# A change to a kernel

A Trainium2 kernel in raw Bass. Each change is traced through the code before it is run; then its result is given, and at the end why.

## The inputs

From the reference program:

~~~python
D_MODEL = 1024
BATCH = 1
SEQ = 512
DEPTH = 1
DA_HEADS = 8
DA_HEAD_DIM = 64
DA_V_DIM = 2 * DA_HEAD_DIM
DA_QK_WIDTH = DA_HEADS * 2 * DA_HEAD_DIM
DA_V_WIDTH = DA_HEADS * DA_V_DIM
DA_Q_BLOCK = 128
SSD_D_INNER = 2 * D_MODEL
SSD_HEAD_DIM = 64
SSD_HEADS = SSD_D_INNER // SSD_HEAD_DIM
SSD_GROUPS = 4
SSD_HEADS_PER_GROUP = SSD_HEADS // SSD_GROUPS
SSD_D_STATE = 128
SSD_BC_WIDTH = SSD_GROUPS * SSD_D_STATE
SSD_XBC_WIDTH = SSD_D_INNER + 2 * SSD_BC_WIDTH
SSD_CONV = 4
SSD_CHUNK = 256
DT_MIN = 0.001
DT_MAX = 0.1
N_BRANCHES = 2
IN_SPLITS = (DA_QK_WIDTH, DA_QK_WIDTH, DA_V_WIDTH, SSD_D_INNER, SSD_XBC_WIDTH, SSD_HEADS, N_BRANCHES * D_MODEL)
IN_WIDTH = sum(IN_SPLITS)
PEER_N_KEYS = 128
PEER_N_EXPERTS = PEER_N_KEYS * PEER_N_KEYS
PEER_HEADS = 8
PEER_TOPK = 16
PEER_QUERY_DIM = 256
PEER_HALF_DIM = PEER_QUERY_DIM // 2
PEER_TOKEN_BLOCK = 512
ALPHA = (2 * DEPTH) ** 0.25
BETA = (8 * DEPTH) ** -0.25
EPS = 1e-5
DEPTH_2 = 2
CHUNK = 64
N_MIXERS = 2
NEG = -1e30
def setup_inputs(seed=0):
    out = dict(first_inputs(seed))
    for name, value in second_inputs(seed + 1).items():
        if name != "x":
            out[name + "_2"] = value
    return out
def setup_inputs(seed=0):
    import zlib
    import numpy as np
    out = dict(_drawn_inputs(seed))
    spreads = {}
    factors = {'b_ada': 5.397,
     'conv_b': 8.0,
     'd_skip': 8.0,
     'ssd_norm_w': 6.539,
     'lambda_q1': 5.484,
     'lambda_k1': 8.0,
     'lambda_q2': 8.0,
     'lambda_k2': 8.0,
     'da_subln_w': 7.525,
     'rw_w2_2': 8.0,
     'rw_a0_2': 8.0,
     'rw_k_k_2': 8.0,
     'rw_k_a_2': 8.0,
     'rw_gn_w_2': 8.0,
     'rw_gn_b_2': 23.952,
     'ml_conv_b_2': 8.0,
     'ml_b_i_2': 64.0,
     'ml_hn_w_2': 8.0}
    for name, (base, spread) in spreads.items():
        noise = np.random.default_rng([zlib.crc32(name.encode()), seed]).standard_normal(out[name].shape)
        drawn = base * np.exp(spread * noise) if base else spread * noise
        out[name] = jnp.asarray(drawn.astype(out[name].dtype))
    for name, factor in factors.items():
        out[name] = (out[name] * factor).astype(out[name].dtype)
    return out
~~~

## The kernel

This version passes the check below. Parts that the changes do not touch are left out, as marked.

~~~python
from contextlib import ExitStack
import numpy as np
import concourse.bass as bass
from concourse import mybir
ALU = mybir.AluOpType
ACT = mybir.ActivationFunctionType
AX_X = mybir.AxisListType.X
F32 = mybir.dt.float32
F32R = mybir.dt.float32r
I32 = mybir.dt.int32
U32 = mybir.dt.uint32
P = 128
S = 512
D = 1024
KT = D // P
# ... lines 16 to 41 left out
class Chain:
# ... lines 43 to 47 left out
    def __call__(self, ins):
        ins.then_inc(self.sem, 1)
        self.n += 1
        self.eng.wait_ge(self.sem, self.n)
class Phase:
# ... lines 53 to 57 left out
    def sb(self, name, shape, dt=F32):
        return self.ctx.enter_context(self.nc.sbuf_tensor(f"{self.name}_{name}", shape, dt))
# ... lines 60 to 67 left out
    def __exit__(self, *a):
        if a[0] is None and self.sems:
# ... lines 70 to 86 left out
        last = nc.tensor.matmul(out, w[:, k], x[:, k], start=(k == 0), stop=(k == n - 1))
# ... lines 88 to 92 left out
        last = nc.tensor.matmul(out, w[1][:, k], x[0][:, k], start=False, stop=(k == n - 1))
# ... lines 94 to 237 left out
def ada_half_sums(nc, link, acc, part, w, csil, weighted):
    link(nc.vector.tensor_scalar(acc, w[:, 0], csil[:, 0:1], None, ALU.mult))
    for k in range(1, KT):
        ins = nc.vector.scalar_tensor_tensor(out=acc if k < KT - 1 else part, in0=w[:, k], scalar=csil[:, k:k + 1],
# ... lines 242 to 244 left out
        else:
            ins.then_inc(weighted, 1)
def ada_columns(nc, out, part, C):
    for n in range(HALF // P):
        last = nc.tensor.matmul(out[:, n:n + 1], part[:, n * P:(n + 1) * P], C.ones[:, 0:1], start=True, stop=True)
# ... lines 250 to 260 left out
    at = 48 * layer
# ... lines 262 to 265 left out
def square_columns(nc, out, sq, C, first, last):
    for tb in range(TB):
        ins = nc.tensor.matmul(out[:, tb:tb + 1], sq[:, tb * P:(tb + 1) * P], C.ones[:, 0:1], start=(first and tb == 0),
# ... lines 269 to 278 left out
def rms_spread(nc, C, out, row):
    for tb in range(TB):
        at = slice(tb * P, (tb + 1) * P)
        ins = nc.tensor.transpose(out[:, at], row[:, at], C.ident[:])
    return ins
def conv_silu_front(nc, dve, link, u, x, taps, bias, col):
    link(nc.vector.tensor_scalar(x, u[:, 0:S], taps(0, col), bias(col), ALU.mult, ALU.add))
    for n in range(1, 4):
        ins = nc.vector.scalar_tensor_tensor(out=x, in0=u[:, n:n + S], scalar=taps(n, col), in1=x,
# ... lines 288 to 293 left out
        self.order = order
        self.index = {(name, j): n for n, (name, j, _) in enumerate(order)}
        self.who = {(name, j): w for name, j, w in order}
        self.place, counts = {}, {}
# ... lines 298 to 317 left out
def branch_rounds():
    order = [("dt", 0, "v")]
    def add(n, *steps):
        order.extend((name, n, who) for name, who in steps)
# ... lines 322 to 375 left out
def branches_phase(nc, io, C, late):
    R = Rounds(branch_rounds())
# ... lines 378 to 380 left out
    SCALE = 0.125
    FIRST = {"q": T_Q, "k": T_K, "v": T_V, "x": T_XS, "z": T_Z, "B": T_B, "C": T_C, "m": T_GA}
    with Phase(nc, "br") as ph:
# ... lines 384 to 421 left out
        ea, at = flat[:, 0:20 * P], flat[:, 20 * P:30 * P]
        t0, t1, dt, cum, one = (yo[0:32, 0], yo[0:32, 1], yo[0:32, 2], yo[0:32, 3], sqb[0:32])
        def of(name, n):
            return bank[:, R.index[name, n] % BANKS]
# ... lines 426 to 436 left out
        with ph.block() as block:
            @block.sync
            def _(sp):
# ... lines 440 to 444 left out
                def store_attention(i):
                    sp.wait_ge(kept_v, R.place["ob", i])
# ... lines 447 to 451 left out
                def store_logits(n):
                    sp.wait_ge(kept_s, R.place["m", n])
# ... lines 454 to 499 left out
            def _(pe):
                stream = [0]
                def result(name, n):
                    pe.wait_ge(kept_s if R.who[name, n] == "s" else kept_v, R.place[name, n])
                def begin(name, n):
                    at_n = R.index[name, n]
                    if at_n >= BANKS:
                        result(*R.order[at_n - BANKS][:2])
                    return bank[:, at_n % BANKS]
# ... lines 509 to 524 left out
                def scores(p, qb):
                    n = (qb + 1) * P
                    if qb == 0:
                        result("k", p)
                    for j in range(2):
                        r = slice(64 * j, 64 * j + 64)
                        out = begin(f"s{qb}{j}", p)
                        nc.tensor.matmul(out[:, 0:n], q[r, p % 2, qb * P:n], k[r, p % 2, 0:n], start=True, stop=True
                                         ).then_inc(rounds, 1)
# ... lines 534 to 597 left out
                def dt_step(kk):
                    pe.wait_ge(modulated, kk + 1)
                    ins = nc.tensor.matmul(dt_out, wdt[:, kk], C.H[:, kk], start=(kk == 0), stop=(kk == KT - 1))
                    if kk == KT - 1:
                        ins.then_inc(rounds, 1)
# ... lines 603 to 671 left out
            def _(act):
                stream = [0]
                def keep(name, n, dst, func=ACT.Copy, part=slice(None), **kw):
                    act.wait_ge(rounds, R.index[name, n] + 1)
                    nc.scalar.activation(dst, of(name, n)[:, part], func, **kw).then_inc(kept_s, 1)
                def w_highs(t):
# ... lines 678 to 680 left out
                    if t >= SLOTS:
                        act.wait_ge(rounds, R.index[W[t - SLOTS]] + 1)
# ... lines 683 to 707 left out
                def silu(kind, n):
                    c = conv_number(kind, n)
                    act.wait_ge(conv_done, c + 1)
                    if kind == "x":
                        if n >= 4:
                            act.wait_ge(tile_done, n - 3)
                        dst = xs[:, n % 4]
                    else:
                        dst = bc[:, int(kind == "C")]
                    nc.scalar.activation(dst, pre[:, c % 2], ACT.Silu).then_inc(silu_done, 1)
                def exps(p, qb):
                    act.wait_ge(max_ready, 4 * p + qb + 1)
                    for j in range(2):
                        u_n = 2 * qb + j
                        nc.scalar.activation(probs(qb)[:, j], probs(qb)[:, j], ACT.Exp, bias=nb[:, u_n:u_n + 1],
                                             scale=SCALE, accum_out=sums[:, u_n:u_n + 1]).then_inc(soft, 1)
# ... lines 724 to 730 left out
                def square_tile(t):
# ... lines 732 to 735 left out
                    if m == 1 and g:
                        act.wait_ge(rounds, R.index["gb", g - 1] + 1)
# ... lines 738 to 740 left out
                def keep_output(p):
# ... lines 742 to 744 left out
                    act.wait_ge(kept_s, R.place["o", p])
# ... lines 746 to 758 left out
                for kk in range(KT):
                    act.wait_ge(modulated, kk + 1)
                    nc.scalar.activation(xh[:, kk], C.H[:, kk], ACT.Copy).then_inc(x_high, 1)
                w_highs(1)
                act.wait_ge(abs_ready, 1)
                nc.scalar.activation(t1, t1, ACT.Exp, scale=-1.0).then_inc(ln_ready, 1)
# ... lines 765 to 767 left out
                for i in range(BR_SLOTS + 1):
# ... lines 769 to 785 left out
                    if i == 0:
                        act.wait_ge(rounds, R.index["dtt", 0] + 1)
                        nc.scalar.activation(cumc[:], of("dtt", 0)[:, 0:P].rearrange("p (b n) -> p b n", n=32), ACT.Copy)
                        nc.scalar.activation(dtc[:], of("dtt", 0)[:, P:2 * P].rearrange("p (b n) -> p b n", n=32),
                                             ACT.Copy).then_inc(kept_s, 1)
# ... lines 791 to 829 left out
            def _(dve):
                link = Chain(dve, chain_s)
                tt, ts, stt = nc.vector.tensor_tensor, nc.vector.tensor_scalar, nc.vector.scalar_tensor_tensor
                def read(name, n):
                    dve.wait_ge(rounds, R.index[name, n] + 1)
                    return of(name, n)
                def kept(ins, name, n):
                    ins.then_inc(kept_v, 1)
                    dve.wait_ge(kept_v, R.place[name, n])
# ... lines 839 to 862 left out
                def conv(kind, n):
                    c = conv_number(kind, n)
                    dve.wait_ge(kept_s, R.place[kind, n])
# ... lines 866 to 886 left out
                def output_tile(t):
# ... lines 888 to 892 left out
                    dve.wait_ge(kept_s, R.place["z", t])
                    tt(yo[:, t % 4], x, zs[:, t % 4], ALU.mult).then_inc(tile_done, 1)
                def output_inverse(p):
                    dve.wait_ge(kept_s, R.place["os", p])
# ... lines 897 to 921 left out
                for kk in range(KT):
                    dve.wait_ge(x_high, kk + 1)
                    tt(xl[:, kk], C.H[:, kk], xh[:, kk], ALU.subtract).then_inc(x_low, 1)
# ... lines 925 to 935 left out
                for i in range(BR_SLOTS + 1):
# ... lines 937 to 957 left out
                    if cur:
                        conv("x", 2 * i)
                        if i == 0:
                            dve.wait_ge(kept_s, R.place["dtt", 0])
# ... lines 962 to 978 left out
    for sb in range(TB):
        last = nc.vector.tensor_scalar(e[:, cb_slice(sb)], rows[:, sb * P:S], col(sb), 0.0, ALU.subtract, ALU.min)
# ... lines 981 to 985 left out
def mix_phase(nc, io, C, late):
# ... lines 987 to 998 left out
    with Phase(nc, "mix") as ph:
# ... lines 1000 to 1021 left out
        def of(kind, i):
            return bank[:, number(kind, i) % BANKS]
        with ph.block() as block:
# ... lines 1025 to 1148 left out
            def _(dve):
# ... lines 1150 to 1164 left out
                def take(t):
# ... lines 1166 to 1170 left out
                    if kind == "a":
                        dve.wait_ge(opened, r + 1)
                        nc.vector.tensor_tensor(mix[:, i], gate[:, r % 2], of(kind, i), ALU.mult).then_inc(kept, 1)
# ... lines 1174 to 1290 left out
                def add(t):
                    dve.wait_ge(squared, t + 1)
                    if t >= 2:
                        dve.wait_ge(added, t - 1)
                    nc.vector.tensor_tensor(total[:], total[:], sq[:, t % 2], ALU.add).then_inc(added, 1)
# ... lines 1296 to 1312 left out
HEADS_PEER, TOPK = 8, 16
# ... lines 1314 to 1380 left out
def peer_phase(nc, io, C):
# ... lines 1382 to 1389 left out
    with Phase(nc, "peer") as ph:
# ... lines 1391 to 1423 left out
        index = ph.sb("index", [P, TB, 2, TOPK], U32)
# ... lines 1425 to 1427 left out
        place = ph.sb("place", [P, 3, TB, TOPK], U32)
# ... lines 1429 to 1490 left out
        with ph.block() as block:
# ... lines 1492 to 1592 left out
            def _(act):
# ... lines 1594 to 1638 left out
                nc.scalar.activation(deviation, banks[:, 7], ACT.Sqrt, scale=1.0 / D, bias=C.eps_ln[:]).then_inc(rooted, 1)
                w_highs(1)
                for k in range(KT):
                    act.wait_ge(scaled, k + 1)
                    nc.scalar.activation(xh[:, k], C.H[:, k], ACT.Identity, bias=ln[:, 1, k:k + 1]).then_inc(x_high, 1)
# ... lines 1644 to 1655 left out
                def deviate(n, tb):
# ... lines 1657 to 1660 left out
                    nc.scalar.activation(spread_x[:, tb:tb + 1], var_sum[:, tb:tb + 1], ACT.Sqrt, scale=1.0 / D,
                                         bias=C.eps_ln[:]).then_inc(rerooted, 1)
# ... lines 1663 to 1820 left out
            def _(dve):
# ... lines 1822 to 1826 left out
                for k in range(KT):
                    nc.vector.tensor_tensor(C.X[:, k], C.X[:, k], C.H[:, KT - 1], ALU.add).then_inc(centered, 1)
# ... lines 1829 to 1866 left out
                for i in range(HEADS_PEER):
# ... lines 1868 to 1870 left out
                    def next_dot():
                        place = next(places)
# ... lines 1873 to 1946 left out
                def add_row(j):
                    dve.wait_ge(v_loaded[j % V_RING], 16 * (j // V_RING + 1))
                    if j == 0:
                        dve.wait_ge(dotted, SLOTS_TOKEN)
                        ins = nc.vector.tensor_scalar(side_p, v_row(j), wside[:, j:j + 1], None, ALU.mult)
                    else:
                        dve.wait_ge(v_added, j)
                        ins = nc.vector.scalar_tensor_tensor(out=side_p, in0=v_row(j), scalar=wside[:, j:j + 1], in1=side_p,
                                                             op0=ALU.mult, op1=ALU.add)
                    ins.then_inc(v_added, 1)
# ... lines 1957 to 2044 left out
def swiglu_phase(nc, io, C, layer):
    with Phase(nc, f"ff{layer}") as ph:
# ... lines 2047 to 2075 left out
        def width(u):
# ... lines 2077 to 2083 left out
        with ph.block() as block:
            @block.sync
            def _(sp):
                for u in range(SLOTS, FF_UNITS):
                    sp.wait_ge(w_low, u - SLOTS + 1)
                    sp.dma_start(wf[:, u % SLOTS, 0:width(u)], source(u)).then_inc(loaded[u % SLOTS], 16)
# ... lines 2090 to 2163 left out
            def _(act):
# ... lines 2165 to 2193 left out
                def x_highs(k):
                    act.wait_ge(scaled, k + 1)
                    nc.scalar.activation(xh[:, k], tmp[:, k], ACT.Identity, bias=C.m(1 + layer, 3, k)).then_inc(x_high, 1)
# ... lines 2197 to 2244 left out
                def add(t):
                    dve.wait_ge(squared, t + 1)
                    if t >= 2:
                        dve.wait_ge(added, t - 1)
                    nc.vector.tensor_tensor(total, total, sq[:, t % 2], ALU.add).then_inc(added, 1)
# ... lines 2250 to 2286 left out
def rwkv_project_phase(nc, io, C, rkv, wl, al, gl, gl2):
# ... lines 2288 to 2293 left out
    with Phase(nc, "rwproj") as ph:
# ... lines 2295 to 2317 left out
        with ph.block() as block:
            @block.sync
            def _(sp):
# ... lines 2321 to 2336 left out
                for dst, src in ((w2, io["w2"]), (a2, io["a2"]), (g2, io["g2"][:, 0:P]), (g2b, io["g2"][:, P:160])):
                    sp.dma_start(dst, src.rearrange("a p n -> p a n")).then_inc(lora_loaded, 16)
# ... lines 2339 to 2346 left out
            def _(dve):
                def mix(dst, which, k):
                    return nc.vector.scalar_tensor_tensor(out=dst, in0=diff[:, k], scalar=C.v("mix", 8 * which + k),
                                                          in1=C.H[:, k], op0=ALU.mult, op1=ALU.add)
# ... lines 2351 to 2357 left out
                def scale(k):
# ... lines 2359 to 2362 left out
                scale(0)
                scale(1)
                for k in range(KT):
                    if k + 2 < KT:
                        scale(k + 2)
                    dve.wait_ge(h_made, k + 1)
                    nc.vector.tensor_tensor(diff[:, k, 1:S], C.H[:, k, 0:S - 1], C.H[:, k, 1:S], ALU.subtract)
                    nc.vector.tensor_scalar(diff[:, k, 0:1], C.H[:, k, 0:1], -1.0, None, ALU.mult).then_inc(diff_s, 1)
# ... lines 2371 to 2404 left out
            def _(pe):
# ... lines 2406 to 2410 left out
                for n, width in enumerate((64, 64, P)):
                    for k in range(KT):
                        pe.wait_ge(small_mixed, KT * n + k + 1)
                        last = nc.tensor.matmul(sacc[0:width, n], ws[:, k, at:at + width], small[n][:, k],
# ... lines 2415 to 2418 left out
                    at += width
# ... lines 2420 to 2446 left out
            def _(act):
# ... lines 2448 to 2463 left out
                for k in range(KT):
                    act.wait_ge(scaled, k + 1)
                    nc.scalar.activation(C.H[:, k], stage[:, k % STAGE], ACT.Identity, bias=C.m(1, 0, k)).then_inc(h_made, 1)
# ... lines 2467 to 2470 left out
                nc.scalar.activation(wl[:], sacc[0:64, 0], ACT.Tanh).then_inc(small_kept, 1)
# ... lines 2472 to 2497 left out
def rwkv_order():
    order = []
    def add(j, *steps):
        if 0 <= j < RW_PAIRS:
            order.extend((name, j, who) for name, who in steps)
# ... lines 2503 to 2532 left out
    return order
def rwkv_banks(order):
    first, owners, last, at = {}, {}, {}, 0
    for name, j, _ in order:
# ... lines 2537 to 2546 left out
def rwkv_heads_phase(nc, io, C, rkv, wl, al, gl, gl2):
    R = Rounds(rwkv_order())
    FIRST, OWNERS = rwkv_banks(R.order)
    HALVES = (slice(0, 64), slice(64, 128))
    HALF = S // 2
    with Phase(nc, "rw") as ph:
        names = ("out_loaded", "masks", "rounds", "kept_s", "kept_v", "squared", "exps", "decays", "inv_k", "at_bt",
                 "kt_made", "bh_kh", "rt_made", "rk_made", "levels", "g_ready", "given", "states", "chained",
                 "squares", "inv_v", "rows_k", "rows_v", "pair_done")
        (out_loaded, masks, rounds, kept_s, kept_v, squared, exps, decays, inv_k, at_bt, kt_made, bh_kh, rt_made,
# ... lines 2557 to 2589 left out
        def columns_of(name, h, c):
# ... lines 2591 to 2598 left out
            return slice(at, at + CHUNK)
# ... lines 2600 to 2609 left out
        def of(name, j):
            at = FIRST[name, j]
            return bank[:, at:at + 2, 0:HALF] if name in RW_PAIRED else bank[:, at]
# ... lines 2613 to 2620 left out
        with ph.block() as block:
            @block.sync
            def _(sp):
                sp.wait_ge(rounds, R.index["la", RW_PAIRS - 1] + 1)
# ... lines 2625 to 2628 left out
            def _(pe):
                issued = iter(R.order)
                def result(name, j):
                    pe.wait_ge(kept_s if R.who[name, j] == "s" else kept_v, R.place[name, j])
                def begin(name, j):
                    assert next(issued)[:2] == (name, j)
                    for owner in OWNERS[name, j]:
                        result(*owner)
                    return FIRST[name, j]
# ... lines 2638 to 2648 left out
                def turn(name, j, src):
                    out = bank[:, begin(name, j)]
                    for m in range(TB):
                        at = slice(m * P, (m + 1) * P)
                        last = nc.tensor.transpose(out[:, at], src[:, at], C.ident[:])
                    last.then_inc(rounds, 1)
                def turn_heads(name, j, src):
                    out = bank[:, begin(name, j)]
                    for c in range(CHUNKS):
                        for r in HALVES:
                            at = slice(c * CHUNK, (c + 1) * CHUNK)
# ... lines 2660 to 2732 left out
                def turned(i, n):
                    result(f"x{n}", i)
                    out = bank[:, begin(f"y{n}", i)]
                    for m in range(TB):
                        at = slice(m * P, (m + 1) * P)
# ... lines 2738 to 2851 left out
            def _(act):
                def keep(name, j, dst, func=ACT.Copy, part=None, **kw):
                    act.wait_ge(rounds, R.index[name, j] + 1)
                    src = of(name, j) if part is None else of(name, j)[:, part]
                    nc.scalar.activation(like(name, dst), src, func, **kw).then_inc(kept_s, 1)
                def square_keys(j):
                    nc.scalar.activation(buf("sq", j), k_of(j), ACT.Square, scale=C.v("k_k", j)).then_inc(squared, 1)
                def decay_rate(j):
                    keep("lw", j, buf("sgw", j), ACT.Sigmoid, bias=C.v("w0", j))
                def in_rate(j):
                    keep("la", j, buf("a", j), ACT.Sigmoid, bias=C.v("a0", j))
# ... lines 2863 to 2866 left out
                def key_norms(j):
                    keep("nk", j, norm[:, 0, j % 2], ACT.Sqrt, part=slice(0, 8))
                def decay_exps(j):
                    act.wait_ge(decays, j + 1)
                    for dst, src in ((wc[:, j % 3], chunked(buf("cum", j))[:, :, CHUNK - 1]), (buf("ce", j), buf("ce", j)),
                                     (buf("dc", j), buf("dc", j))):
                        nc.scalar.activation(dst, src, ACT.Exp, scale=DECAY).then_inc(exps, 1)
                def total_exps(j):
                    cum = buf("cum", j)
                    nc.scalar.activation(buf("sgw", j), cum, ACT.Exp, scale=-DECAY).then_inc(exps, 1)
                    act.wait_ge(exps, 5 * j + 4)
                    nc.scalar.activation(cum, cum, ACT.Exp, scale=DECAY).then_inc(exps, 1)
# ... lines 2879 to 2882 left out
                def keep_within(j):
                    act.wait_ge(rounds, R.index["yw", j] + 1)
                    nc.scalar.activation(by_parity(buf("y", j)), blocks_of(of("yw", j)), ACT.Copy).then_inc(kept_s, 1)
                def square_outputs(j):
                    act.wait_ge(kept_v, R.place["mu", j])
                    nc.scalar.activation(buf("x", j), buf("y", j), ACT.Square).then_inc(squares, 1)
                def output_spread(j):
                    keep("va", j, norm[:, 1, j % 2], ACT.Sqrt, part=slice(0, 8), scale=1.0 / CHUNK, bias=eps[:])
                def expand(made, j, which, dst, done):
                    act.wait_ge(made, j + 1)
                    nc.scalar.activation(dst.rearrange("p (n d) -> p n d", d=CHUNK),
# ... lines 2894 to 2897 left out
                for i, nxt, cur, prv, old in rwkv_rounds():
# ... lines 2899 to 2946 left out
                    if 0 <= i + 2 < RW_PAIRS:
                        if cur:
                            act.wait_ge(rounds, R.index["bo", i] + 1)
                        square_keys(i + 2)
            @block.gpsimd
            def _(pool):
                for i in range(RW_PAIRS):
                    pool.wait_ge(kept_v, R.place["at", i])
                    for n in range(1, 6):
                        if n > 2:
                            pool.wait_ge(rounds, R.index[f"q{n - 2}", i] + 1)
                        elif i:
                            pool.wait_ge(rounds, R.index[f"q{n + 3}", i - 1] + 1)
# ... lines 2960 to 2962 left out
            def _(dve):
# ... lines 2964 to 2966 left out
                def read(name, j):
                    dve.wait_ge(rounds, R.index[name, j] + 1)
                    return of(name, j)
                def kept(ins, name, j):
                    ins.then_inc(kept_v, 1)
                    dve.wait_ge(kept_v, R.place[name, j])
                def masked(name, j, dst, mask):
                    kept(tt(blocks(buf(dst, j)), blocks_of(read(name, j)), wide_blocks(mask), ALU.mult), name, j)
# ... lines 2975 to 2981 left out
                def decays_of(j):
                    dve.wait_ge(kept_s, R.place["lw", j])
# ... lines 2984 to 2988 left out
                def key_inverse(j):
                    dve.wait_ge(kept_s, R.place["nk", j])
                    link(nc.vector.tensor_scalar(norm[:, 0, j % 2], norm[:, 0, j % 2], 1e-12, None, ALU.max))
                    nc.vector.reciprocal(inv[:, 0, j % 2], norm[:, 0, j % 2]).then_inc(inv_k, 1)
                def weighted_keys(j):
                    dve.wait_ge(kept_s, R.place["la", j])
# ... lines 2995 to 3019 left out
                def next_state(j, c):
                    dve.wait_ge(chained, 6 * j + c)
                    dve.wait_ge(states, 7 * j + c)
                    at = slice(c * CHUNK, (c + 1) * CHUNK)
                    stt(out=buf("st", j)[:, (c + 1) * CHUNK:(c + 2) * CHUNK], in0=buf("st", j)[:, at],
                        scalar=wc[:, j % 3, c:c + 1], in1=gy[:, c % 2, 0:CHUNK], op0=ALU.mult, op1=ALU.add).then_inc(states, 1)
                def output_sum(j):
                    dve.wait_ge(kept_s, R.place["yw", j])
# ... lines 3028 to 3032 left out
                def output_inverse(j):
                    dve.wait_ge(kept_s, R.place["va", j])
# ... lines 3035 to 3111 left out
                        center(i - 1)
ML_PAIRS = 4
ML_TILES = 6 * ML_PAIRS
def mlstm_tiles():
    tiles = []
    for i in range(ML_PAIRS):
# ... lines 3118 to 3124 stand in the diff
        p, cur = i - 1, i < ML_PAIRS
        if cur:
# ... lines 3127 to 3136 stand in the diff
        if cur:
            add(2 * i, ("v", "s"))
        if i == 0:
            add(0, ("gt", "s"))
        if p >= 0:
# ... lines 3142 to 3161 left out
    return order
def mlstm_phase(nc, io, C):
    R = Rounds(mlstm_rounds())
# ... lines 3165 to 3168 left out
    SCORE_AT = [(0, 0, S), (1, 0, 384), (2, 0, 256), (1, 384, P)]
    with Phase(nc, "ml") as ph:
        loaded = C.early["ml"]
        names = ("gates_loaded", "x_high", "x_low", "w_high", "w_low", "rounds", "kept_s", "kept_v", "bias_ready",
# ... lines 3173 to 3175 left out
        (gates_loaded, x_high, x_low, w_high, w_low, rounds, kept_s, kept_v, bias_ready, front, logged, rows_ready,
         m_stored, rows_loaded, zeroed, conv_done, silu_done, shifted, exp_done, weighted, squared, var_ready, rooted,
         factor, f_rows, out_done, o_high, o_low, n_rooted, n_inverted, f_row, scaled, x_squared, added, presummed) = (ph.sem(n) for n in names)
        chain_s = ph.sem("chain")
        xh, xl = ph.sb("xh", [P, KT, S], F32R), ph.sb("xl", [P, KT, S], F32R)
        oh, ol = ph.sb("oh", [P, KT, S], F32R), ph.sb("ol", [P, KT, S], F32R)
# ... lines 3182 to 3188 stand in the diff
        gate = ph.sb("gate", [P, 4, S])
        num, sq, frow = (ph.sb(n, [P, 2, S]) for n in ("num", "sq", "frow"))
        ngc, emc = ph.sb("ngc", [P, TB, 8]), ph.sb("emc", [P, TB, 8])
        den, s1, var, fac = (ph.sb(n, [P, 2, TB]) for n in ("den", "s1", "var", "fac"))
        esum = ph.sb("esum", [P, 2, S - P])
# ... lines 3194 to 3199 left out
        li, fx, t, f, ng, m, one, em = (flat[0:8, n * S:(n + 1) * S] for n in range(8))
        COL = 48 * 2 + 8 * 2
        def of(name, n):
            return bank[:, R.index[name, n] % BANKS]
# ... lines 3204 to 3208 left out
        with ph.block() as block:
            @block.sync
            def _(sp):
                sp.dma_start(wg[:], io["w_ml_gates"]).then_inc(gates_loaded, 16)
                for tile, (kind, n) in enumerate(W):
# ... lines 3214 to 3219 left out
                    if tile == 5:
                        sp.wait_ge(m_stored, 16)
                        for h in range(2 * PAIRS):
                            sp.dma_start(C.H[:, h], io["stabilisers"][0, h:h + 1].broadcast_to([P, S])
# ... lines 3224 to 3237 left out
            def _(pe):
                stream = [0]
                def result(name, n):
                    pe.wait_ge(kept_s if R.who[name, n] == "s" else kept_v, R.place[name, n])
                def begin(name, n):
                    at_n = R.index[name, n]
                    if at_n >= BANKS:
                        result(*R.order[at_n - BANKS][:2])
                    return bank[:, at_n % BANKS]
# ... lines 3247 to 3262 left out
                def output(n, first, end):
                    out = begin("y", n) if first == 0 else of("y", n)
                    pe.wait_ge(w_low, ML_TILES + n + 1)
                    s = (ML_TILES + n) % SLOTS
                    for kk in range(first, end):
                        pe.wait_ge(o_low, kk + 1)
                        nc.tensor.matmul(out, wh[:, s, kk], oh[:, kk], start=(kk == 0), stop=False)
# ... lines 3270 to 3288 stand in the diff
                    out = begin("n", h)
                    for sb in range(TB):
                        last = nc.tensor.matmul(out[:, sb * P:S], v[:, buf(h), sb], e[:, buf(h), cb_slice(sb)],
                                                start=(sb == 0), stop=(sb == TB - 1))
                    last.then_inc(rounds, 1)
# ... lines 3294 to 3314 left out
                def spread(h):
                    pe.wait_ge(f_rows, h + 1)
                    out = begin("f", h)
                    for tb in range(TB):
                        at_b = slice(tb * P, (tb + 1) * P)
                        last = nc.tensor.transpose(out[:, at_b], frow[:, h % 2, at_b], C.ident[:])
                    last.then_inc(rounds, 1)
# ... lines 3322 to 3346 stand in the diff
                    if cur:
                        project("v", 2 * i)
                    if i == 0:
                        pe.wait_ge(logged, 3)
                        out = begin("gt", 0)
                        for n, src in enumerate((ng, em)):
# ... lines 3353 to 3387 left out
            def _(act):
                stream = [0]
                def keep(name, n, dst, func=ACT.Copy):
                    act.wait_ge(rounds, R.index[name, n] + 1)
                    nc.scalar.activation(dst, of(name, n), func).then_inc(kept_s, 1)
                def w_highs(tile):
# ... lines 3394 to 3396 left out
                    if tile >= SLOTS:
                        act.wait_ge(rounds, R.index[W[tile - SLOTS]] + 1)
                    nc.scalar.activation(wh[:, tile % SLOTS], wf[:, tile % 2], ACT.Copy).then_inc(w_high, 1)
                def evict(kind, n):
# ... lines 3401 to 3403 left out
                    if kind in "qk":
# ... lines 3405 to 3413 left out
                def silu(c):
                    act.wait_ge(conv_done, c + 1)
                    if c >= 2:
                        act.wait_ge(rounds, R.index["c2", 2 * (c // 2) - 1] + 1)
                    nc.scalar.activation(qk[:, c % 2], pre[:, c % 2], ACT.Silu).then_inc(silu_done, 1)
                def keep_numerator(h):
# ... lines 3420 to 3422 left out
                    act.wait_ge(kept_s, R.place["n", h])
# ... lines 3424 to 3430 left out
                def root(h):
                    act.wait_ge(var_ready, h + 1)
                    nc.scalar.activation(var[:, h % 2], var[:, h % 2], ACT.Sqrt, scale=1.0 / P, bias=eps[:]
# ... lines 3434 to 3443 left out
                for kk in range(KT):
                    act.wait_ge(scaled, kk + 1)
                    nc.scalar.activation(C.H[:, kk], tmp[:, kk % 4], ACT.Identity, bias=C.m(2, 0, kk))
                    nc.scalar.activation(xh[:, kk], tmp[:, kk % 4], ACT.Identity, bias=C.m(2, 0, kk)).then_inc(x_high, 1)
                    if kk == 2:
# ... lines 3449 to 3458 stand in the diff
                act.wait_ge(front, 2)
                nc.scalar.activation(t, t, ACT.Ln).then_inc(logged, 1)
                evict("k", 0)
                act.wait_ge(front, 3)
                nc.scalar.activation(em, em, ACT.Exp, scale=-1.0).then_inc(logged, 1)
                for i in range(PAIRS + 1):
# ... lines 3465 to 3473 left out
                    if i == 0:
                        act.wait_ge(rounds, R.index["gt", 0] + 1)
                        for n, dst in enumerate((ngc, emc)):
                            last = nc.scalar.activation(dst[:], of("gt", 0)[:, 8 * TB * n:8 * TB * (n + 1)].rearrange(
                                "p (b n) -> p b n", n=8), ACT.Copy)
                        last.then_inc(kept_s, 1)
# ... lines 3480 to 3501 left out
                for n in range(KT):
                    w_highs(ML_TILES + n + SLOTS)
                    act.wait_ge(kept_v, R.place["y", n])
# ... lines 3505 to 3508 left out
            def _(dve):
                link = Chain(dve, chain_s)
                tt, ts, stt = nc.vector.tensor_tensor, nc.vector.tensor_scalar, nc.vector.scalar_tensor_tensor
                def read(name, n):
                    dve.wait_ge(rounds, R.index[name, n] + 1)
                    return of(name, n)
                def kept(ins, name, n):
                    ins.then_inc(kept_v, 1)
                    dve.wait_ge(kept_v, R.place[name, n])
                def conv(kind, n):
                    c = 2 * n + (kind == "k")
                    dve.wait_ge(kept_s, R.place[kind, n])
# ... lines 3521 to 3524 left out
                def decays(h):
                    dve.wait_ge(rows_loaded, 16 * 2 * PAIRS)
                    decay_weights(nc, dve, e[:, buf(h)], C.H[:, h], lambda sb: ngc[:, sb, h:h + 1]
                                  ).then_inc(shifted, 1)
                def weights(h):
# ... lines 3530 to 3535 left out
                    def weigh(sb):
                        n, at, width = SCORE_AT[sb]
                        return stt(out=parts[sb], in0=parts[sb], scalar=0.125, in1=read(f"c{n}", h)[:, at:at + width],
                                   op0=ALU.mult, op1=ALU.mult)
                    kept(weigh(0), "c0", h)
                    weigh(1)
                    kept(weigh(3), "c1", h)
                    kept(weigh(2), "c2", h)
                    dve.sem_inc(weighted, 1)
                def column_parts(h):
                    if h >= 2:
                        dve.wait_ge(rounds, R.index["d", h - 2] + 1)
# ... lines 3548 to 3571 left out
                def output(h):
                    x = num[:, h % 2]
                    kept(stt(out=x, in0=x, scalar=C.v("hn_w", h), in1=read("f", h), op0=ALU.mult, op1=ALU.mult), "f", h)
                    dve.wait_ge(kept_s, R.place["g", h])
# ... lines 3576 to 3585 left out
                def add(n):
                    dve.wait_ge(x_squared, n + 1)
                    if n >= 2:
                        dve.wait_ge(added, n - 1)
                    tt(total, total, sq[:, n % 2], ALU.add).then_inc(added, 1)
                dve.wait_ge(n_rooted, 1)
                nc.vector.reciprocal(small[:, 1], small[:, 0]).then_inc(n_inverted, 1)
                for kk in range(KT):
                    stt(out=tmp[:, kk % 4], in0=C.X[:, kk], scalar=C.m(2, 1, kk), in1=read("nf", 0), op0=ALU.mult,
                        op1=ALU.mult).then_inc(scaled, 1)
                    if kk == KT - 1:
                        dve.wait_ge(scaled, KT)
                        dve.sem_inc(kept_v, 1)
# ... lines 3599 to 3605 stand in the diff
                dve.wait_ge(logged, 1)
                ts(t, t, 1.0, None, ALU.add).then_inc(front, 1)
                dve.wait_ge(logged, 2)
                link(stt(out=fx, in0=fx, scalar=0.0, in1=t, op0=ALU.min, op1=ALU.subtract))
                link(nc.vector.tensor_tensor_scan(f, one, fx, 0.0, ALU.mult, ALU.add))
                tt(ng, f, li, ALU.subtract).then_inc(rows_ready, 1)
# ... lines 3612 to 3615 left out
                for i in range(PAIRS + 1):
# ... lines 3617 to 3631 left out
                    if cur:
                        if i == 0:
                            dve.wait_ge(kept_s, R.place["gt", 0])
# ... lines 3635 to 3653 left out
def final_phase(nc, io, C):
    with Phase(nc, "final") as ph:
# ... lines 3656 to 3660 left out
        with ph.block() as block:
# ... lines 3662 to 3671 left out
            def _(dve):
# ... lines 3673 to 3675 left out
                for k in range(KT):
                    nc.vector.scalar_tensor_tensor(out=C.H[:, k], in0=C.X[:, k], scalar=C.v("final", k), in1=spread[:],
                                                   op0=ALU.mult, op1=ALU.mult).then_inc(made, 1)
            @block.sync
            def _(sp):
                for k in range(KT):
                    sp.wait_ge(made, k + 1)
                    sp.dma_start(io["out"][:, k], C.H[:, k]).then_inc(stored, 16)
# ... lines 3684 to 3686 left out
        def sb(name, shape):
            return ctx.enter_context(nc.sbuf_tensor(name, shape, F32))
# ... lines 3689 to 3697 left out
class Consts:
    def __init__(self, nc, ctx):
        def sb(name, shape, dt=F32):
            return ctx.enter_context(nc.sbuf_tensor(name, shape, dt))
        self.X, self.H = sb("X", [P, KT, S]), sb("H", [P, KT, S])
# ... lines 3703 to 3714 left out
        self.early = {name: [ctx.enter_context(nc.semaphore(f"early_{name}{r}")) for r in range(2)]
                      for name in ("br", "mix", "rwproj", "ff0", "ml", "ff1")}
# ... lines 3717 to 3725 left out
        C = Consts(nc, ctx)
        first_block(nc, io, C)
        second_block(nc, io, C)
def tiles(w, n=P):
    rows, cols = w.shape
    return np.ascontiguousarray(w.reshape(rows // P, P, cols // n, n).transpose(2, 1, 0, 3))
def columns(v):
    return np.asarray(v).reshape(-1, P).T
def layouts(i):
    i = {k: np.asarray(v) for k, v in i.items()}
    w_in = i["w_in"][0]
    o_dt = 8192
    arrays = {
        "x": i["x"][0].T.reshape(KT, P, S).transpose(1, 0, 2),
        "w_ada": np.concatenate([tiles(w, 512) for w in (i["w_ada"][0], i["ada_w_2"][0], i["ada_w_2"][1])]),
        "w_in": tiles(np.concatenate([w_in[:, :o_dt], w_in[:, o_dt + 32:]], axis=1)),
        "w_dt": w_in[:, o_dt:o_dt + 32].reshape(KT, P, 32).transpose(1, 0, 2),
# ... lines 3743 to 3747 left out
        "u": i["peer_u"][0].reshape(P, P, KT, P).transpose(0, 3, 2, 1),
        "u_rows": i["peer_u"][0],
        "v": i["peer_v"][0].reshape(P, P, D),
    }
    def pad(v):
        v = np.asarray(v).reshape(-1)
        return np.concatenate([v, np.zeros(P - v.size, v.dtype)])[:, None]
    conv, mlc = i["conv_w"][0], i["ml_conv_w_2"][0]
    parts = {
        "c": columns(i["c"]), "c2": columns(i["c_2"]), "b_ada": columns(i["b_ada"]), "ada_b2": columns(i["ada_b_2"]),
        **{f"conv_w{n}": columns(conv[n]) for n in range(4)}, "conv_b": columns(i["conv_b"]),
        "d_skip": columns(np.repeat(i["d_skip"][0], 64)), "ssd_norm": columns(i["ssd_norm_w"]),
        "subln": columns(i["da_subln_w"]),
        "lam": np.concatenate([pad(i[f"lambda_{n}"]) for n in ("q1", "k1", "q2", "k2")], axis=1),
        "head_ssd": np.concatenate([pad(i["dt_bias"]), pad(i["a_log"])], axis=1),
        "head_ml": np.concatenate([pad(i["ml_b_i_2"]), pad(i["ml_b_f_2"])], axis=1),
# ... lines 3764 to 3773 left out
    arrays["vec"] = np.concatenate([parts[name] for name, _ in VEC_PARTS], axis=1)
    arrays.update(second_layouts(i))
    return {k: np.ascontiguousarray(a) for k, a in arrays.items()}
def second_layouts(i):
    rw, ml = i["rw_w_in_2"][0], i["ml_w_in_2"][0]
    big = np.concatenate([rw[:, 0:D], rw[:, D + 64:3 * D + 64]], axis=1)
    small = np.concatenate([rw[:, D:D + 64], rw[:, 3 * D + 64:]], axis=1)
    gu = [tiles(w).reshape(2, FF_TILES, P, KT, P).transpose(1, 0, 2, 3, 4).reshape(2 * FF_TILES, P, KT, P)
          for w in i["ffn_w_gu_2"]]
    return {
        "w_rw": tiles(big),
        "w_rw_small": small.reshape(KT, P, 288).transpose(1, 0, 2),
        "w2": i["rw_w2_2"][0].reshape(64, KT, P).transpose(1, 0, 2),
        "a2": i["rw_a2_2"][0].reshape(64, KT, P).transpose(1, 0, 2),
# ... lines 3788 to 3794 stand in the diff
    }
def kernel(**inputs):
    import concourse.bacc as bacc
    from concourse.bass_utils import run_bass_kernel_spmd
    arrays = layouts(inputs)
# ... lines 3800 to 3808 left out
    return np.ascontiguousarray(got.transpose(1, 0, 2).reshape(D, S).T)[None]
~~~

## The check

Each version is built for the chip and then run in the instruction-level simulator with its race detector on. The run must end, and the outputs must be finite and agree with the reference within bounds. A version can fail by a data race, a semaphore race, a deadlock, NaN or inf, wrong values, a read of memory that it has not written, or a refusal by the build. The simulator fills memory that was never written with NaN and refuses most reads of bytes that still belong to an earlier tile. The race detector takes semaphore waits and drains, with what follows from them, as order. Queue order serves between TensorE's matmuls and transposes, except in the row-tile case below; on another engine it does not order a compute instruction's write after an earlier compute instruction's read, whatever the distance. It also counts as data races, when nothing orders them, two engines on one PSUM bank and 32-partition quadrant, reads included; two matmuls from different row tiles of one tiling mode into one bank and quadrant; and two Pool instructions in which different Q7 cores both read or both write the same 16 partitions, the cores being counted from each operand's start partition. A wait on an engine's compute instruction covers its earlier compute instructions. Most reads of SBUF or PSUM bytes last written under another tensor's name are refused, padding included.

## Change 1, to the kernel above

~~~diff
--- before.py
+++ after.py
@@ -3118,7 +3118,7 @@
         tiles += [("q", i), ("k", i), ("v", 2 * i), ("v", 2 * i + 1), ("g", 2 * i), ("g", 2 * i + 1)]
     return tiles + [("y", t) for t in range(KT)]
 def mlstm_rounds():
-    order = [("nf", 0, "v"), ("gi", 0, "s"), ("gf", 0, "s")]
+    order = [("nf", 0, "v"), ("gif", 0, "s")]
     def add(n, *steps):
         order.extend((name, n, who) for name, who in steps)
     for i in range(ML_PAIRS + 1):
@@ -3127,10 +3127,9 @@
             add(i, ("q", "s"))
         if p >= 0:
             add(2 * p, ("c0", "v"), ("c1", "v"), ("c2", "v"))
+            add(2 * p + 1, ("c0", "v"), ("c1", "v"), ("c2", "v"))
         if cur:
             add(i, ("k", "s"))
-        if p >= 0:
-            add(2 * p + 1, ("c0", "v"), ("c1", "v"), ("c2", "v"))
         if p >= 1:
             add(2 * p - 2, ("f", "v"))
             add(2 * p - 1, ("f", "v"))
@@ -3182,7 +3181,7 @@
         wf = C.wf
         assert W[0] == ("q", 0) and W[1] == ("k", 0) and len(W) % 2 == 0
         wh, wl = ph.sb("wh", [P, SLOTS, KT, P], F32R), ph.sb("wl", [P, SLOTS, KT, P], F32R)
-        wg = ph.sb("wg", [P, KT, 16])
+        wg = ph.sb("wg", [P, KT, 40])
         u, pre, qk = ph.sb("u", [P, 2, S + 3]), ph.sb("pre", [P, 2, S]), ph.sb("qk", [P, 2, S])
         vn, v = ph.sb("vn", [P, 2, S]), ph.sb("v", [P, 4, TB, P])
         e = ph.sb("e", [P, 4, CB_LEN])
@@ -3270,19 +3269,20 @@
                         nc.tensor.matmul(out, wh[:, s, kk], ol[:, kk], start=False, stop=False)
                         last = nc.tensor.matmul(out, wl[:, s, kk], oh[:, kk], start=False, stop=(kk == KT - 1))
                     return last
-                def scores(h):
-                    i = h // 2
+                def scores(i):
                     pe.wait_ge(silu_done, 2 * i + 2)
-                    r = slice(64 * (h % 2), 64 * (h % 2) + 64)
-                    outs = [begin("c0", h), None, None]
+                    outs = {}
                     for sb in (0, 1, 3, 2):
                         n, at, width = SCORE_AT[sb]
-                        if outs[n] is None:
-                            outs[n] = begin(f"c{n}", h)
-                        last = nc.tensor.matmul(outs[n][:, at:at + width], qk[r, 1, sb * P:(sb + 1) * P],
-                                                qk[r, 0, sb * P:S], start=True, stop=True)
-                        if sb != 1:
-                            last.then_inc(rounds, 1)
+                        for j in range(2):
+                            if sb != 3:
+                                outs[n, j] = begin(f"c{n}", 2 * i + j)
+                            r = slice(64 * j, 64 * j + 64)
+                            last = nc.tensor.matmul(outs[n, j][:, at:at + width], qk[r, 1, sb * P:(sb + 1) * P],
+                                                    qk[r, 0, sb * P:S], start=True, stop=True)
+                            if j == 0 and sb != 1:
+                                last.then_inc(rounds, 1)
+                    last.then_inc(rounds, 3)
                 def numerator(h):
                     result("vt", h)
                     pe.wait_ge(weighted, h + 1)
@@ -3322,25 +3322,21 @@
                 pe.wait_ge(f_row, 1)
                 rms_spread(nc, C, begin("nf", 0), row).then_inc(rounds, 1)
                 pe.wait_ge(gates_loaded, 16)
-                gate_out = [begin(name, 0)[0:8] for name in ("gi", "gf")]
+                gate_out = begin("gif", 0)[0:40]
                 def gate_step(kk):
                     pe.wait_ge(x_high, kk + 1)
-                    for n in range(2):
-                        ins = nc.tensor.matmul(gate_out[n], wg[:, kk, 8 * n:8 * n + 8], C.H[:, kk], start=(kk == 0),
-                                               stop=(kk == KT - 1))
-                        if kk == KT - 1:
-                            ins.then_inc(rounds, 1)
+                    ins = nc.tensor.matmul(gate_out, wg[:, kk], C.H[:, kk], start=(kk == 0), stop=(kk == KT - 1))
+                    if kk == KT - 1:
+                        ins.then_inc(rounds, 1)
                 gate_step(0)
                 for i in range(PAIRS + 1):
                     p, cur = i - 1, i < PAIRS
                     if cur:
                         project("q", i)
                     if p >= 0:
-                        scores(2 * p)
+                        scores(p)
                     if cur:
                         project("k", i)
-                    if p >= 0:
-                        scores(2 * p + 1)
                     if p >= 1:
                         spread(2 * p - 2)
                         spread(2 * p - 1)
@@ -3449,10 +3445,11 @@
                         w_highs(0)
                 w_highs(1)
                 act.wait_ge(bias_ready, 1)
-                for n, (name, dst) in enumerate((("gi", li), ("gf", fx))):
-                    act.wait_ge(rounds, R.index[name, 0] + 1)
-                    nc.scalar.activation(dst, of(name, 0)[0:8], ACT.Tanh, bias=b[:, n:n + 1], scale=1.0 / 15.0
-                                         ).then_inc(kept_s, 1)
+                act.wait_ge(rounds, R.index["gif", 0] + 1)
+                for n, dst in enumerate((li, fx)):
+                    last = nc.scalar.activation(dst, of("gif", 0)[32 * n:32 * n + 8], ACT.Tanh, bias=b[:, n:n + 1],
+                                                scale=1.0 / 15.0)
+                last.then_inc(kept_s, 1)
                 act.wait_ge(front, 1)
                 nc.scalar.activation(t, t, ACT.Exp, scale=-1.0).then_inc(logged, 1)
                 evict("q", 0)
@@ -3599,7 +3596,7 @@
                     if kk:
                         low(kk - 1)
                 low(KT - 1)
-                dve.wait_ge(kept_s, R.place["gf", 0])
+                dve.wait_ge(kept_s, R.place["gif", 0])
                 link(ts(li, li, 15.0, None, ALU.mult))
                 link(ts(fx, fx, 15.0, None, ALU.mult))
                 stt(out=t, in0=fx, scalar=-1.0, in1=fx, op0=ALU.mult, op1=ALU.max).then_inc(front, 1)
@@ -3788,7 +3785,8 @@
         "g2": i["rw_g2_2"][0].reshape(160, KT, P).transpose(1, 0, 2),
         "w_rw_out": tiles(i["rw_w_out_2"][0]),
         "w_ml": tiles(ml[:, :3 * D]),
-        "w_ml_gates": ml[:, 3 * D:].reshape(KT, P, 16).transpose(1, 0, 2),
+        "w_ml_gates": np.pad(ml[:, 3 * D:].reshape(KT, P, 2, 8), ((0, 0),) * 3 + ((0, 24),)
+                             ).reshape(KT, P, 64)[..., :40].transpose(1, 0, 2),
         "w_ml_out": tiles(i["ml_w_out_2"][0]),
         "w_gu": np.concatenate(gu),
         "w_down": np.concatenate([tiles(w) for w in i["ffn_w_down_2"]]),
~~~

### Trace

1. The hunks, in order.
 - `mlstm_rounds` start: `gi`, `gf` become one entry `gif`; every later index drops by one, and so does every later `s` place.
 - Slot body: `c0 c1 c2` of head 2p+1 move ahead of `("k", "s")`.
 - `wg` grows from [P, KT, 16] to [P, KT, 40] F32.
 - `scores(h)` becomes `scores(i)`: both heads interleaved, increments on `rounds` changed, one of them by 3.
 - PE gates: one M=40 matmul per kk in place of two with M=8.
 - PE slot loop: one `scores(p)` before `project("k", i)`.
 - ACT: two Tanh activations read partitions 0:8 and 32:40 of one bank, with one `kept_s`.
 - DVE waits on `R.place["gif", 0]`.
 - The host pads `w_ml_gates`.

2. Host layout. `ml[:, 3*D:]` is [1024, 16], reshaped to (8,128,2,8). The pad tuple has three (0,0) pairs and (0,24), which gives (8,128,2,32), then (8,128,64), cut to 40 and transposed to (128,8,40). Input gates sit in columns 0–7, zeros in 8–31, forget gates in 32–39. That matches `wg` and `sp.dma_start(wg[:], io["w_ml_gates"])`. The DRAM declaration is left out.

3. Space. `wg` goes from 8·16·4 = 512 to 8·40·4 = 1280 bytes per partition, so growth is 768. `SLOTS`, `flat` and other buffers are left out, so no total can be formed. Nothing printed shows the limit being crossed, though the phase is visibly large.

4. Gate matmul. `gate_out = begin("gif", 0)[0:40]` is 40 partitions × 512 fp32, one bank. `start=(kk == 0)` clears the quadrants written, 0–31 and 32–63, and the eight steps accumulate there. The interleaved `q` group is at index 2, another bank, so the zero region of one cannot clear the other. Partition 32+n receives column 32+n of `wg`, which is forget gate n. One increment at kk = 7 stands for one entry at index 1. The calls for kk above 0 are left out, but the step function still increments exactly once.

5. ACT read. `of("gif", 0)[32 * n:32 * n + 8]` for n=1 starts at partition 32 and its destination `fx` is `flat[0:8, ...]`. Is a shift from quadrant 1 to quadrant 0 legal for this engine, with the bias at partition 0? The Trainium skill's VectorE page restricts two SBUF inputs in different quadrants, and the compiler check there names VectorE operations. Here the tensor input is PSUM, the engine is ScalarE, and both start partitions are quadrant starts. The padding to 32 places the operand exactly there. The skill does not spell out a ScalarE rule, so a small doubt remains about the bias. The bytes read were all written by the matmul.

6. Gate synchronisation. ACT waits `rounds >= 2`, meaning `nf` and `gif` are complete. Both Tanhs run, and the second increments `kept_s` to 1. `R.place["gif", 0]` is 1, because `nf` is a `v` entry. DVE waits for 1, and a wait on the second covers the first, so `li` and `fx` are both ready. The next user of the bank is index 9, with `result` on `gif` through `R.order[at_n - BANKS]` if BANKS is 8; its wait covers both reads too. Counts close: one entry and one increment fewer on `rounds` and `kept_s`.

7. `scores(p)` by hand, p=0. `SCORE_AT` is indexed by sb.
 - sb=0, n=0: begin c0/h0, matmul, +1; begin c0/h1, matmul, no increment.
 - sb=1, n=1, width 384: begin c1/h0 and c1/h1, no increments.
 - sb=3, n=1 at 384: no begin, since `sb != 3` fails; j=0 gives +1.
 - sb=2, n=2: begin c2/h0, +1; begin c2/h1, no increment in the loop.
 - After the loop `last` is the h1 matmul of sb=2, which takes +3.
 The total is 6 for six entries. The order list runs c0,c1,c2 of head 0, then of head 1. The first three increments complete c0, c1, c2 of head 0 exactly, and the +3 arrives when all of head 1 is complete. TensorE matmuls complete in program order, so `read(f"c{n}", h)` never passes early. p=3 is the same with heads 6 and 7.

8. Is an increment of 3 legal? The Trainium skill's overview pairs DMA semaphores with 16 and compute semaphores with 1. Its wording does not say the builder refuses a larger one, and `then_inc` takes the amount as an argument. No instruction gets two increments: the last matmul has j=1, so the loop leaves it bare. This remains the least certain operand of the diff.

9. Row tiles. j=0 uses partitions 0–63 and j=1 uses 64–127, so neighbouring matmuls may overlap. Do they share a bank? The six entries have consecutive indices, hence six distinct banks if BANKS is 8. Within c1 of one head, sb=1 and sb=3 use the same row tile. An older owner of a bank has been evicted before reuse, through `result` in `begin`. No collision follows. The definition of `BANKS` is left out.

10. Deadlock. Let `q` sit at index s. Formerly c0..c2 of head 2p waited for s-7..s-5, `k` for s-4, and head 2p+1 for s-3..s-1. Now the six wait for s-7..s-2 and `k` for s-1. All these precede `q`; none is in the current group. `k` now waits for later owners than before: could keeping s-1 need `k` of this slot? Keeps on each engine follow list order, since `kept` waits for its `place`; those of earlier entries come before `q` on ACT and before c0 on DVE. The conv of `k` itself needs ACT's eviction of `k`, which follows them. No cycle appears in the printed lines, though DVE's slot loop is largely left out.

11. Operands of the moved scores. `pe.wait_ge(silu_done, 2 * i + 2)` covers both q and k of the pair, as before. `silu` waits on `c2` of head 2·(c//2)-1 before overwriting `qk`; its index now lies at the +3, after every read of `qk` by both heads. The `v` order among c entries is unchanged, because only an `s` entry moved, so `kept_v` places still match `weights`.

12. Weighing. Round counts, places, bank reuse and layout all agree. The riskiest new access is the ACT read at partition 32 into partition 0, supported by the quadrant padding and the `rounds` wait; next is `last.then_inc(rounds, 3)`. If anything fails, a refusal by the build (increment amount, bias partition or space) comes before a hang. A pass is forecast.

Verdict before the run: it passes the check (chance of passing: 80 in 100).

### Result

The version passed the check. It also gave the right result on a Trainium2 chip.

## Why change 1 passed

A near version deadlocked:

~~~text
DeadlockException: Deadlock detected!
simulate(): machine quiescent with 20 timeline(s) still parked — deadlock:
  core 0 I-30773: parked on SemWait { wait: SyncWait { sync_type: semaphore, id: 150, ant_name: Some("ml_w_low"), wait_mode: sem_ge_imm, wait_value: Some(12), wait_reg: None }, receive_overhead_ns: 0 }
  core 0 I-30842: parked on SemWait { wait: SyncWait { sync_type: semaphore, id: 149, ant_name: Some("ml_w_high"), wait_mode: sem_ge_imm, wait_value: Some(12), wait_reg: None }, receive_overhead_ns: 35 }
[cut]
~~~

From that version to this one:

~~~diff
--- before.py
+++ after.py
@@ -3127,7 +3127,6 @@
             add(i, ("q", "s"))
         if p >= 0:
-            for n in range(3):
-                add(2 * p, (f"c{n}", "v"))
-                add(2 * p + 1, (f"c{n}", "v"))
+            add(2 * p, ("c0", "v"), ("c1", "v"), ("c2", "v"))
+            add(2 * p + 1, ("c0", "v"), ("c1", "v"), ("c2", "v"))
         if cur:
             add(i, ("k", "s"))
@@ -3282,6 +3281,7 @@
                             last = nc.tensor.matmul(outs[n, j][:, at:at + width], qk[r, 1, sb * P:(sb + 1) * P],
                                                     qk[r, 0, sb * P:S], start=True, stop=True)
-                            if sb != 1:
+                            if j == 0 and sb != 1:
                                 last.then_inc(rounds, 1)
+                    last.then_inc(rounds, 3)
                 def numerator(h):
                     result("vt", h)
~~~

The delicate place is the order of the `c` entries against the order in which DVE keeps them. `weights(h)` evicts one head at a time: `kept(weigh(0), "c0", h)`, then `c1`, then `c2`, and `kept` makes DVE wait for `R.place[name, n]` straight after its own increment. So the `v` entries must stand in the order DVE issues them: all three of head 2p, then those of 2p+1.

In this version the two `add` lines list them so. The increments agree: with `if j == 0 and sb != 1`, head 2p's three banks give +1 each, and `last.then_inc(rounds, 3)` releases head 2p+1's three after the last matmul, total 6.

The near version listed c0, c0, c1, c1, c2, c2. There `c1` of head 2p is the third of the six, yet it is DVE's second eviction: `kept_v` is one short of the place it then waits for, and the missing increment is DVE's own, for head 2p+1's `c0`, later in its program. DVE stops for ever. The message prints only waits on `ml_w_low` and `ml_w_high` for 12; no wait on `ml_kept_v` stands in the printed part, so that these are downstream of DVE's stop is inferred. The deciding rule comes from the code.

The trace in hindsight. Steps 7 and 11 decided it: the increments match the list order, and "`kept_v` places still match `weights`". That last point, the one the near version broke, got half a sentence and was never counted. Step 9 holds: it makes its bank count conditional on the unseen `BANKS` and says so. Step 10 says "`k` now waits for later owners than before": true, s-1 instead of s-4, and it rests on left-out slot loops. Its reason "Keeps on each engine follow list order, since `kept` waits for its `place`" is false: the wait does not make the order, it turns a mismatch into a deadlock, as in the near version, which has the same `kept`. Step 3 could form no space total. The pass settles, for this build, the increment of 3, the space, and the ScalarE read at partition 32 with its output at 0 and its bias `b[:, n:n + 1]`, whose definition is left out; the chip run gave the right result too.

To carry over. When a list of rounds fixes the semaphore values for bank reuse, check after reordering it that each evicting engine still issues its evictions in list order, and that the producer's increments reach each entry's count only when that bank is complete.
